# A change to a kernel

A Trainium2 kernel in raw Bass. Each change is traced through the code before it is run; then its result is given, and at the end why.

## The inputs

From the reference program:

~~~python
D_MODEL = 2048
BATCH = 1
SEQ = 256
DEPTH = 1
CHUNK = 64
D_MIX = D_MODEL
NORM_EPS = 1e-6
DSA_WIDTH = D_MIX // 2
DSA_HEAD_DIM = 128
DSA_HEADS = DSA_WIDTH // DSA_HEAD_DIM
IDX_HEADS = 16
IDX_DIM = 64
TOPK_MAX = 256
ROPE_THETA = 10000.0
RWKV_WIDTH = D_MIX - DSA_WIDTH
RWKV_HEAD_DIM = 64
RWKV_HEADS = RWKV_WIDTH // RWKV_HEAD_DIM
DECAY_LORA = 64
AICL_LORA = 64
GATE_LORA = 160
GN_EPS = 64e-5
N_GROUPS = 4
EXPERTS_PER_GROUP = 4
N_EXPERTS = N_GROUPS * EXPERTS_PER_GROUP
TOP_K_IN_GROUP = 2
D_EXPERT = 512
DSA_SPLITS = (DSA_WIDTH, DSA_WIDTH, DSA_WIDTH, IDX_HEADS * IDX_DIM, IDX_DIM, IDX_HEADS)
RWKV_SPLITS = (RWKV_WIDTH, DECAY_LORA, RWKV_WIDTH, RWKV_WIDTH, AICL_LORA, GATE_LORA)
DSA_COLS = sum(DSA_SPLITS)
RWKV_COLS = sum(RWKV_SPLITS)
IN_COLS = DSA_COLS + RWKV_COLS
A_HEADS = 8
A_EXPAND = 128
A_HEAD_V = 128
A_WIDTH = A_HEADS * A_EXPAND
A_CHUNK = 16
B_GROUPS = ((128, 1), (512, 4), (2048, 16))
B_HEADS_PER_GROUP = 4
B_HEAD_DIM = 64
C_WIDTH = 768
def setup_inputs(seed=0):
    out = dict(first_inputs(seed))
    for name, value in second_inputs(seed + 1).items():
        if name != "x":
            out[name + "_2"] = value
    return out
def setup_inputs(seed=0):
    import zlib
    import numpy as np
    out = dict(_drawn_inputs(seed))
    spreads = {}
    factors = {'q_gain': 7.277,
     'k_gain': 8.0,
     'k_k': 22.336,
     'k_a': 3.0,
     'ln_x_w': 6.824,
     'ln_x_b': 26.91,
     'b_route_group': 8.0,
     'b_route_expert': 29.315,
     'rel_bias_2': 49.662,
     'mix_norm_pre_2': 5.194,
     'mix_norm_post_2': 86.251,
     'b_gate_2': 37.926,
     'hgrn_norm_w_2': 53.989,
     'conv_b_2': 64.0,
     'conv_ln_g_2': 200.0,
     'conv_ln_b_2': 200.0,
     'mlp_norm_pre_2': 21.656,
     'mlp_norm_post_2': 88.651,
     'g_ffn': 4.797}
    for name, (base, spread) in spreads.items():
        noise = np.random.default_rng([zlib.crc32(name.encode()), seed]).standard_normal(out[name].shape)
        drawn = base * np.exp(spread * noise) if base else spread * noise
        out[name] = __import__('jax').numpy.asarray(drawn.astype(out[name].dtype))
    for name, factor in factors.items():
        out[name] = (out[name] * factor).astype(out[name].dtype)
    return out
~~~

## The kernel

This version passes the check below. Parts that the changes do not touch are left out, as marked.

~~~python
from contextlib import ExitStack
import numpy as np
import concourse.bass as bass
from concourse import mybir
F32 = mybir.dt.float32
F32R = mybir.dt.float32r
U32 = mybir.dt.uint32
ALU = mybir.AluOpType
ACT = mybir.ActivationFunctionType
AX = mybir.AxisListType
P = 128
D = 2048
S = 256
T = S // P
KT = D // P
RING = 8
FEW = 4
KC = 4
NB = 512
HD, NH = 128, 8
IH, ID = 16, 64
AW = NH * HD
RH, RN = 16, 64
TOPK = 64
QCH = 64
LW, LA, LG = 64, 64, 160
# ... lines 27 to 34 left out
GH, GK = 8, 128
GW = GH * GK
BH, BD = 12, 64
# ... lines 38 to 40 left out
CT = CW // P
# ... lines 42 to 65 left out
        block = u // (2 * h) == w // (2 * h)
# ... lines 67 to 104 left out
def over(ap, axis, n):
    a = ap.unsqueeze(axis)
    shape = list(a.shape)
    shape[axis] = n
    return a.broadcast_to(shape)
class Steps:
    def __init__(self, engine, sem):
        self.engine, self.sem, self.n = engine, sem, 0
# ... lines 113 to 117 left out
class Ring:
    def __init__(self, nc, sem, buf):
        self.buf = buf
        self.full = [sem(f"slot{i}_full") for i in range(RING)]
        self.free = [sem(f"slot{i}_free") for i in range(RING)]
        self.loads, self.uses = [0] * RING, [0] * RING
# ... lines 124 to 126 left out
    def load(self, sp, slot, src, k, cols=NB, view=None):
        sp.wait_ge(self.free[slot], k)
        dst = (self.buf if view is None else view)[:, slot, :, 0:cols]
        sp.dma_start(dst, src).then_inc(self.full[slot], 16)
    def first(self, sp, src, slots=RING, begin=0, view=None):
        for j in range(begin, slots):
            ap = src(0, j)
            self.load(sp, j, ap, self.loads[j] + 1, ap.shape[-1], view)
            self.loads[j] += 1
    def rest(self, sp, src, iters, body, slots=RING):
# ... lines 137 to 147 left out
    def done(self, engine, j, i, body, slots=RING):
        engine.wait_ge(self.free[j % slots], i * (body // slots) + (self.uses[j % slots] + j // slots + 2))
    def used(self, iters, body, slots=RING):
        for n in range(slots):
            self.uses[n] += iters * body // slots
class Split:
    HALF = KC // 2
    def __init__(self, stage, ring, act, body, ready=None, slots=RING, width=NB, view=None):
        self.view = ring.buf if view is None else view
        self.ring, self.act, self.body, self.nc = ring, act, body, stage.chip.nc
        self.ready, self.slots = ready is not None, slots
        self.w = [stage.sb(f"w_{n}", [P, 4, self.HALF, width], F32R) for n in ("hi", "lo")]
        self.a = ready if self.ready else [stage.sb(f"a_{n}", [P, KT, S], F32R) for n in ("hi", "lo")]
        self.hi_done, self.lo_done, self.half_used, self.act_hi, self.act_lo = (
            stage.sem(n) for n in ("hi_done", "lo_done", "half_used", "act_hi", "act_lo"))
    def parts(self, k, t):
        tt = slice(t * P, (t + 1) * P)
        return self.a[0][:, k, tt], self.a[1][:, k, tt]
    def begin_scalar(self, sc, cols=lambda j: NB):
        for q in range(4):
            ks = slice(q * KC, (q + 1) * KC)
            self.nc.scalar.copy(self.a[0][:, ks], self.act[:, ks]).then_inc(self.act_hi, 1)
            if q < 2:
                self.hi(sc, q, 0, cols(q))
    def begin_vector(self, ve, cols=lambda j: NB):
        for q in range(4):
            ks = slice(q * KC, (q + 1) * KC)
            ve.wait_ge(self.act_hi, q + 1)
            self.nc.vector.tensor_tensor(self.a[1][:, ks], self.act[:, ks], self.a[0][:, ks].bitcast(F32),
                                         ALU.subtract).then_inc(self.act_lo, 1)
            if q < 2:
                self.lo(ve, q, 0, cols(q))
    def begin_tensor(self, pe):
        pe.sem_inc(self.half_used, 2)
    def part_hi(self, q):
        ks = slice(q * KC, (q + 1) * KC)
        self.nc.scalar.copy(self.a[0][:, ks], self.act[:, ks]).then_inc(self.act_hi, 1)
    def part_lo(self, ve, q):
        ks = slice(q * KC, (q + 1) * KC)
        ve.wait_ge(self.act_hi, q + 1)
        self.nc.vector.tensor_tensor(self.a[1][:, ks], self.act[:, ks], self.a[0][:, ks].bitcast(F32),
                                     ALU.subtract).then_inc(self.act_lo, 1)
    def chunks(self, make, engine, i, first, last, cols=lambda j: NB):
        for j in range(first, last):
            make(engine, j, i, cols(j))
# ... lines 193 to 196 left out
    def done(self, engine, j, i=0):
        self.ring.done(engine, j, i, self.body, self.slots)
    def half_done(self, engine, j):
        engine.wait_ge(self.half_used, j + 3)
    def hi_half(self, sc, j, half, i, cols=NB):
        ring, slot = self.ring, j % self.slots
# ... lines 203 to 210 left out
    def hi(self, sc, j, i, cols=NB):
        for half in range(2):
            self.hi_half(sc, j, half, i, cols)
    def lo_half(self, ve, j, half, i, cols=NB):
# ... lines 215 to 218 left out
    def lo(self, ve, j, i, cols=NB):
        for half in range(2):
            self.lo_half(ve, j, half, i, cols)
    def use_half(self, pe, j, half, out, parts, k0, first, last, cols=NB, tiles=T, i=0):
        pe.wait_ge(self.lo_done, self._halves(j, half, i))
        for k in range(self.HALF):
            kk = half * self.HALF + k
# ... lines 226 to 233 left out
    def use(self, pe, j, i, out, parts, k0, first, last, cols=NB, tiles=T):
        if not self.ready:
            pe.wait_ge(self.act_lo, k0 // KC + 1)
        for half in range(2):
            self.use_half(pe, j, half, out, parts, k0, first and half == 0, last and half == 1, cols, tiles, i)
# ... lines 239 to 244 left out
def inverse_root(nc, step, x, y, tmp, asked, rooted):
    step.engine.sem_inc(asked, 1)
    step.engine.wait_ge(rooted, 1)
    step(nc.vector.reciprocal(y, y))
    step(nc.vector.tensor_tensor(tmp, y, y, ALU.mult))
    step(nc.vector.tensor_tensor(tmp, tmp, x, ALU.mult))
    step(nc.vector.tensor_scalar(tmp, tmp, -0.5, 1.5, ALU.mult, ALU.add))
    step(nc.vector.tensor_tensor(y, y, tmp, ALU.mult))
def root(nc, x, y, asked, rooted):
    nc.scalar.wait_ge(asked, 1)
    nc.scalar.activation(y, x, ACT.Sqrt).then_inc(rooted, 1)
class Chip:
    def __init__(self, nc, ctx, dram):
        self.nc, self.dram = nc, dram
        self.psum = ctx.enter_context(nc.psum_tensor("psum", [P, 8, 512], F32))
        self.const = ctx.enter_context(nc.sbuf_tensor("const", [P, MAIN], F32))
        self.ring = Ring(nc, lambda n: ctx.enter_context(nc.semaphore(n)),
                         ctx.enter_context(nc.sbuf_tensor("ring", [P, RING, KC, NB], F32)))
        self.cols = ctx.enter_context(nc.sbuf_tensor("cols", [P, P], F32))
        self.warm = ctx.enter_context(nc.sbuf_tensor("warm", [P, 1], F32))
    def c(self, name):
        at, n = COL[name]
        return self.const[:, at:at + n]
    def warm_root(self):
        self.nc.scalar.activation(self.warm[:], self.c("ones")[:, 0:1], ACT.Sqrt)
class Stage:
    def __init__(self, chip, name):
        self.chip, self.name, self.ctx, self.sems = chip, name, ExitStack(), []
# ... lines 273 to 280 left out
    def sb(self, name, shape, dt=F32):
        return self.ctx.enter_context(self.chip.nc.sbuf_tensor(f"{self.name}_{name}", shape, dt))
    def sem(self, name):
        self.sems.append(self.chip.nc.alloc_semaphore(f"{self.name}_{name}"))
        return self.sems[-1]
# ... lines 286 to 294 left out
def load_parameters(chip, x, y, sums, zero, first_weights):
    nc, ring, d = chip.nc, chip.ring, chip.dram
    with Stage(chip, "par") as st:
        rows = st.sb("rows", [P, P])
        loaded, rows_in, turned, cleared = (st.sem(n) for n in ("loaded", "rows_in", "turned", "cleared"))
        x_in = [st.sem(f"x_in{t}") for t in range(T)]
        with nc.Block() as block:
            @block.sync
            def _(sp):
                src = d["x"][0].rearrange("(t p) n -> t p n", p=P)
                for t in range(T):
                    sp.dma_start(x[:, t], src[t]).then_inc(x_in[t], 16)
                ring.first(sp, first_weights, 3, 0, ring.packed(W1, FEW))
            @block.tensor
            def _(pe):
                for slot in range(RING):
                    pe.sem_inc(ring.free[slot], 1)
                pe.wait_ge(loaded, 16)
                pe.wait_ge(rows_in, 16 * len(CC))
                nc.tensor.transpose(chip.psum[:, 0, 0:NPAR], rows[0:NPAR, :],
                                    chip.c("ident")[0:NPAR, 0:NPAR]).then_inc(turned, 1)
            @block.vector
            def _(ve):
                nc.vector.memset(zero, 0.0).then_inc(cleared, 1)
                ve.wait_ge(turned, 1)
                nc.vector.tensor_copy(chip.cols[:, 0:NPAR], chip.psum[:, 0, 0:NPAR]).then_inc(cleared, 1)
# ... lines 321 to 333 left out
class Normed:
    def __init__(self, chip, st, x, y, sums, out, gain, shift=None):
        self.chip, self.x, self.y, self.sums, self.out, self.gain, self.shift = chip, x, y, sums, out, gain, shift
        self.mean, self.rs, self.tmp = (st.sb(f"n_{n}", [P, T]) for n in ("mean", "rs", "tmp"))
        self.dve, self.asked, self.rooted, self.scaled, self.turned, self.left, self.left2 = (
            st.sem(f"n_{n}") for n in ("dve", "asked", "rooted", "scaled", "turned", "left", "left2"))
        self.groups = KT // 2
    def bank(self, g):
        return self.chip.psum[:, 2 + g % 6]
    def root(self):
        root(self.chip.nc, self.mean[:], self.rs[:], self.asked, self.rooted)
    def factors(self, ve):
        nc, step = self.chip.nc, Steps(ve, self.dve)
# ... lines 347 to 350 left out
        at = slice(q * NB, (q + 1) * NB)
# ... lines 352 to 395 left out
class Modulation:
    def __init__(self, chip, ctx):
        nc = chip.nc
        self.chip, self.used, self.loaded, self.left, self.start = chip, 0, 0, 0, 0
        self.row = ctx.enter_context(nc.sbuf_tensor("ada_row", [P, NB], F32))
        self.copied, self.stored = (ctx.enter_context(nc.semaphore(f"ada_{n}")) for n in ("copied", "stored"))
        at = CC["c_2"][0]
        self.c = lambda k: chip.cols[:, at + k:at + k + 1].broadcast_to([P, 32])
        self.bank = lambda part: chip.psum[:, 7]
    def source(self, i, j):
        part, k = divmod(self.loaded + j, KT)
        w = self.chip.dram["w_ada_2"][0]
        return w[k * P:(k + 1) * P, part * D:(part + 1) * D].rearrange("p (b n) -> p b n", n=NB)
# ... lines 409 to 414 left out
    def spare_sync(self, sp):
        for j in range(self.SPARE):
# ... lines 417 to 419 left out
            sp.dma_start(self.tiles[j % 2], self.source(0, j)).then_inc(self.filled[j % 2], 16)
# ... lines 421 to 434 left out
    def spare_scalar(self, sc):
        for part in range(self.SPARE // KT):
            yield self.spare_tick(part * KT + KT - 1) + 1
            sc.wait_ge(self.spent, part * KT + KT)
            self.row_out(sc)
    def spared(self):
        self.used = self.loaded = self.SPARE
    def begin(self):
        ring = self.chip.ring
        self.loads, self.uses, self.start = list(ring.loads), list(ring.uses), self.loaded
        self.loaded += RING
    def end(self, upto):
        ring, n = self.chip.ring, (upto - self.start) // RING
        ring.loads, ring.uses = [x + n - 1 for x in self.loads], [x + n for x in self.uses]
    def load(self, sp, upto):
        for j in range(self.loaded, upto):
            self.chip.ring.load(sp, j % RING, self.source(0, 0), self.loads[j % RING] + (j - self.start) // RING)
            self.loaded += 1
    def use(self, pe, n):
        ring, nc = self.chip.ring, self.chip.nc
        for j in range(self.used, self.used + n):
            part, k = divmod(j, KT)
# ... lines 457 to 467 stand in the diff
        self.row_out(sc)
    def row_out(self, sc):
        part, nc = self.left, self.chip.nc
        if part:
            sc.wait_ge(self.stored, 16 * part)
        nc.scalar.copy(self.row[:], self.bank(part)).then_inc(self.copied, 1)
        sc.wait_ge(self.copied, part + 1)
        to = self.chip.dram["mod"][0, part * D:(part + 1) * D].rearrange("(b n) -> b n", n=NB)
        sc.dma_start(to, self.row[0:P:32]).then_inc(self.stored, 16)
# ... lines 477 to 483 stand in the diff
    R0 = K0 + AW
    CUR = R0 + AW
    Q, H = RH // 2, QCH
    SLOT = T * RH
    QUARTERS, LEVELS = 4, 5
    FILLS = LEVELS * QUARTERS
    half = lambda i: slice(H * i, H * i + H)
# ... lines 491 to 512 stand in the diff
        arT = part(0, 2).rearrange("p (j q s) -> p j q s", j=2, q=Q)
        aT, rT, bT, kT = (tokens_of(part(i)) for i in range(4))
        five = lambda a: a.rearrange("p (t h q c) -> p t h q c", t=T, h=2, q=Q)
        flat = lambda a: a.rearrange("p t n -> p (t n)")
        ABt, N_, AkT, RkT, NT = part(4), part(5), part(6), part(7), flat(sig_w[:])
        RbT = r.rearrange("p t (h q c) -> p t h q c", h=2, q=Q)
        X, Av, v, v_prev, Ga, mu_v = part(0), part(0), part(2), part(3), part(3), flat(state[:])
        tall = lambda a: a.rearrange("p (t n) -> p t n", t=T)
# ... lines 521 to 525 left out
        (small_in, ups_in, gup_in, k_in, rows_in, r_in, rk_in, masks_in, v_in, dve, pool_dve, ones_in, mixed, small,
         turned, made, sig, asked, rooted, cum, gate_left, lam_made, exps, act, ready) = (st.sem(n) for n in (
# ... lines 528 to 535 left out
        at = lambda r0, a, n: d["proj1"][r0:r0 + S, DSA_COLS + a:DSA_COLS + a + n].rearrange("(t p) n -> p t n", p=P)
        mu_of = lambda a, n: row(d["rwkv_shift_mix"][:, a:a + n])
        with nc.Block() as block:
            @block.sync
            def _(sp):
# ... lines 541 to 544 left out
                sp.dma_start(cur[:, :, K0:K0 + AW], at(1, AW + LW, AW)).then_inc(k_in, 16)
                sp.dma_start(prev[:, :, K0:K0 + AW], at(0, AW + LW, AW)).then_inc(k_in, 16)
                sp.dma_start(mu[:, K0:K0 + AW], mu_of(AW + LW, AW)).then_inc(k_in, 16)
                sp.dma_start(ups[0:LW, 0], d["w_decay_up"][0]).then_inc(ups_in, 16)
                sp.dma_start(ups[0:LA, 1], d["w_aicl_up"][0]).then_inc(ups_in, 16)
                sp.dma_start(ups[LW:LW + 1, 0], d["w0"]).then_inc(ups_in, 16)
                sp.dma_start(ups[LA:LA + 1, 1], d["a0"]).then_inc(ups_in, 16)
                sp.dma_start(rows[:, 0], row(d["k_k"])).then_inc(rows_in, 16)
                sp.dma_start(rows[:, 1], row(d["k_a"])).then_inc(rows_in, 16)
                sp.dma_start(gup[:], d["w_gate_lora_up"][0, 0:P]).then_inc(gup_in, 16)
                sp.dma_start(gup2[:], d["w_gate_lora_up"][0, P:LG]).then_inc(gup_in, 16)
                sp.dma_start(cur[:, :, R0:R0 + AW], at(1, 0, AW)).then_inc(r_in, 16)
                sp.dma_start(prev[:, :, R0:R0 + AW], at(0, 0, AW)).then_inc(r_in, 16)
                sp.dma_start(mu[:, R0:R0 + AW], mu_of(0, AW)).then_inc(r_in, 16)
                sp.dma_start(rows[:, 2], row(d["r_k"].rearrange("a h c -> a (h c)"))).then_inc(rk_in, 16)
# ... lines 560 to 564 left out
            def _(po):
                step = Steps(po, pool_dve)
                nc.gpsimd.memset(low[LW:LW + 1, 0:2], 1.0).then_inc(ones_in, 1)
                po.wait_ge(masks_in, 16)
                eye = over(mask("rw_ident"), 1, SLOT)
                po.wait_ge(ready, 3)
# ... lines 571 to 732 left out
            def _(pe):
# ... lines 734 to 736 left out
                        mm = nc.tensor.transpose(bank[0:n, j, t * P:(t + 1) * P], cur[:, t, at_:at_ + n], chip.c("ident"))
# ... lines 738 to 894 left out
                for c in range(2 * T):
# ... lines 896 to 921 left out
                    if s_bank is not None:
                        for q in range(Q):
                            for hp in range(2):
                                mm = nc.tensor.matmul(bank[half(hp), s_bank, q * RN:(q + 1) * RN], Wa[half(hp), c, q, 0],
                                                      s_in[half(hp), q * RN:(q + 1) * RN], start=False, stop=q == Q - 1)
                        mm.then_inc(sd, 1)
                    for q in range(Q):
                        for hp in range(2):
# ... lines 930 to 1024 stand in the diff
    def __init__(self, chip, st):
        self.d = chip.dram
        self.w, self.b = st.sb("w", [P, KT, NG + NE]), st.sb("b", [P, NG + NE])
        self.masks = st.sb("masks", [P, NCONST - RT0])
        self.w_in, self.b_in, self.masks_in = (st.sem(n) for n in ("w_in", "b_in", "masks_in"))
    def load(self, sp):
        w, b, d = self.w, self.b, self.d
        sp.dma_start(w[:, :, 0:NG], d["w_route_group"][0].rearrange("(k p) n -> p k n", p=P)).then_inc(self.w_in, 16)
        sp.dma_start(w[:, :, NG:], d["w_route_expert"][0].rearrange("(k p) n -> p k n", p=P)).then_inc(self.w_in, 16)
        sp.dma_start(b[:, 0:NG], row(d["b_route_group"])).then_inc(self.b_in, 16)
        sp.dma_start(b[:, NG:], row(d["b_route_expert"])).then_inc(self.b_in, 16)
        sp.dma_start(self.masks[:], d["consts"][:, RT0:NCONST]).then_inc(self.masks_in, 16)
def normed_parts(chip, name, x, y, parts, gain, ada, inputs):
    nc, bank = chip.nc, chip.psum
    with Stage(chip, name) as st:
        mean, scale, tmp = st.sb("mean", [P, T]), st.sb("scale", [P, T]), st.sb("tmp", [P, T])
        summed, dve, asked, rooted, scaled, turned, hi_made, lo_made = (
            st.sem(n) for n in ("summed", "dve", "asked", "rooted", "scaled", "turned", "hi_made", "lo_made"))
        groups = KT // 2
        src = lambda k: bank[:, k // 2 % 4, k % 2 * S:(k % 2 + 1) * S]
        with nc.Block() as block:
            @block.sync
            def _(sp):
                inputs.load(sp)
                ada.load(sp, 96)
            @block.scalar
            def _(sc):
                for t in range(T):
                    nc.scalar.activation(y[:, t], x[:, t], ACT.Square, accum_out=mean[:, t:t + 1]).then_inc(summed, 1)
                root(nc, mean[:], scale[:], asked, rooted)
                for g in range(groups):
                    sc.wait_ge(turned, g + 1)
                    for k in (2 * g, 2 * g + 1):
                        ins = nc.scalar.activation(parts[0][:, k], src(k), ACT.Identity, scale=gain[:, k:k + 1])
                    ins.then_inc(hi_made, 1)
# ... lines 1060 to 1074 left out
            def _(pe):
                ada.use(pe, 8)
                pe.wait_ge(scaled, T)
                for g in range(groups):
                    if g >= 4:
                        pe.wait_ge(lo_made, g - 3)
                    for q in range(2 * T):
                        k, t = 2 * g + q // T, q % T
                        mm = nc.tensor.transpose(bank[:, g % 4, q * P:(q + 1) * P], y[:, t, k * P:(k + 1) * P],
                                                 chip.c("ident"))
                    mm.then_inc(turned, 1)
class Routing:
    def __init__(self, ctx, nc):
        sb = lambda n, s, dt=F32: ctx.enter_context(nc.sbuf_tensor(f"rt_{n}", s, dt))
        self.parts = [sb(f"a_{n}", [P, KT, S], F32R) for n in ("hi", "lo")]
        self.slot_parts = [sb(f"s_{n}", [P, KT, SLOTS], F32R) for n in ("hi", "lo")]
        self.order = sb("order", [P, NG], mybir.dt.int32)
        self.share, self.slot_share = sb("share", [P, T, EPG]), sb("slot_share", [P, NG, EPG])
def expert_chunk(sp, rt, source):
    n_up, one, last = 8, 12, len(ROUNDS) - 1
# ... lines 1095 to 1106 left out
def route(chip, y, rt, back, gain, ada, inputs, source):
    nc, d, bank = chip.nc, chip.dram, chip.psum
    N = NG + NE
    with Stage(chip, "route") as st:
        w, b, masks, w_in, b_in, masks_in = inputs.w, inputs.b, inputs.masks, inputs.w_in, inputs.b_in, inputs.masks_in
        w_parts = [st.sb(f"w_{n}", [P, KT, N], F32R) for n in ("hi", "lo")]
# ... lines 1113 to 1120 left out
        place, mine, where = st.sb("place", [P, T]), st.sb("mine", [P, T]), st.sb("where", [P, T, NG])
        ahead, orders = st.sb("ahead", [P, T, NG]), st.sb("orders", [P, NG])
        slots = st.sb("slots", [P, T, SLOTS], F32R)
        exact = slots[:].bitcast(F32)
        y_hi, y_lo = (st.sb(f"y_{n}", [P, T, D], F32R) for n in ("hi", "lo"))
# ... lines 1126 to 1134 left out
        spare = (5, 6, 7, 0)
# ... lines 1136 to 1138 left out
            def _(sp):
                sp.wait_ge(ordered, 1)
                chip.ring.first(sp, expert_chunk(sp, rt, source))
# ... lines 1142 to 1296 left out
ROUNDS = ((1, 0), (1, 1), (1, 2), (0, 0), (1, 3), (2, 0), (2, 1), (0, 1),
          (2, 2), (2, 3), (3, 0), (0, 2), (3, 1), (3, 2), (3, 3), (0, 3))
def experts(chip, x1, rt, back, he, sums, ada, mod, modc, squares, source, next_weights):
    nc, ring, bank, d = chip.nc, chip.ring, chip.psum, chip.dram
    n_up, one = 8, 12
    last = len(ROUNDS) - 1
    body = len(ROUNDS) * one
# ... lines 1304 to 1306 left out
    rows = lambda s: P if rank(s) == 0 else CAP[rank(s)]
    low = lambda s, b: (4 if b % 2 == 0 else 6) if rank(s) == 0 else 4 + b
    ends = lambda s: rank(s) > 0 and ROUNDS[s][1] == EPG - 1
    with Stage(chip, "moe") as st:
        split = Split(st, ring, None, body, ready=rt.parts)
        heT = [st.sb(f"heT_{n}", [P, KC, S], F32R) for n in ("hi", "lo")]
        n_mod = 6 * KT
        mod_rows, mod_bias = (mod[0:n_mod, n * P:(n + 1) * P] for n in range(2))
        mod_in, mod_dve, mod_turned, mod_made, squared = (
            st.sem(n) for n in ("mod_in", "mod_dve", "mod_turned", "mod_made", "squared"))
        act_done, he_done, turned, heT_hi, heT_lo, added, placed, returned = (
            st.sem(n) for n in ("act_done", "he_done", "turned", "heT_hi", "heT_lo", "added", "placed", "returned"))
        def parts(s):
# ... lines 1320 to 1328 left out
            def _(sp):
                chunk = expert_chunk(sp, rt, source)
                sp.wait_ge(ada.stored, 16 * 6)
                sp.dma_start(mod_rows, d["mod"][0:1].rearrange("a (r p) -> (a r) p", p=P)).then_inc(mod_in, 16)
                sp.dma_start(mod_bias, d["b_ada_2"].rearrange("a (r p) -> (a r) p", p=P)).then_inc(mod_in, 16)
                ring.rest(sp, chunk, 1, body)
                ring.first(sp, next_weights, FEW)
# ... lines 1336 to 1378 left out
                nc.tensor.transpose(bank[:, 7, 0:n_mod], mod_rows, chip.c("ident")[0:n_mod, 0:n_mod]).then_inc(mod_turned, 1)
# ... lines 1380 to 1493 left out
    nc, ring, bank, d = chip.nc, chip.ring, chip.psum, chip.dram
    flat = act[:].rearrange("p (t k) s -> p t (k s)", t=T)
    gate, bias, at_row = flat[:, 0], flat[:, 1], slice(part * D, (part + 1) * D)
# ... lines 1497 to 1499 left out
    body, last = one * per, SLICES - 1
    rounds, left = divmod(last, per)
    pair = lambda b: 4 if b % 2 == 0 else 6
    base = lambda e: n_up + e * one
    at = lambda i, e, step, first: i * (per * step) + (e * step + first)
    with Stage(chip, "mlp") as st:
        split = Split(st, ring, act, body)
        n_sums = st.sb("n_sums", [P, T, 2])
        norm = Normed(chip, st, x, out, n_sums[:], act, gain, shift)
# ... lines 1509 to 1513 left out
        heT = [st.sb(f"heT_{n}", [P, KC, S], F32R) for n in ("hi", "lo")]
        act_done, he_done, turned, heT_hi, heT_lo, added = (
            st.sem(n) for n in ("act_done", "he_done", "turned", "heT_hi", "heT_lo", "added"))
        weight, squares, warm = st.sb("weight", [P, D]), st.sb("squares", [P, T, D // NB]), st.sb("warm", [P, 1])
        ss, rs, nt = (st.sb(n, [P, T]) for n in ("ss", "rs", "nt"))
        rows_in, dve, squared, asked, rooted, summed, stored = (
            st.sem(n) for n in ("rows_in", "dve", "squared", "asked", "rooted", "summed", "stored"))
# ... lines 1521 to 1563 left out
                def step(i, e):
                    up(i, base(e))
                    down(i, e, base(e) + n_up)
                    pe.wait_ge(added, at(i, e, 4, 4))
                    turn_he(i, e)
# ... lines 1569 to 1586 left out
                def step(i, e):
                    turned_hi(i, e)
                    hi(i, base(e), 2, 6)
                    f(i, e, base(e) + 3)
                    hi(i, base(e), 6, one + 2)
# ... lines 1592 to 1636 left out
                def step(i, e):
                    turned_lo(i, e)
                    lo(i, base(e), 2, n_up + 2)
                    f(i, e)
                    for b in range(4):
                        lo(i, base(e), n_up + 2 + b, n_up + 3 + b)
                        add(i, e, b, base(e) + n_up + b)
# ... lines 1644 to 1693 left out
        mm = nc.tensor.transpose(bank[:, q * P:(q + 1) * P], x, ident)
# ... lines 1695 to 1699 left out
        self.now, self.parts = 0, [[part, next(part)] for part in parts]
# ... lines 1701 to 1705 left out
    def rest(self):
        while any(due is not None for _, due in self.parts):
            self()
class Rooms:
    def __init__(self, chip, st):
        self.slots = chip.ring.buf[:, FEW:].rearrange("p s k n -> p (s k n)")
# ... lines 1712 to 1721 left out
        self.chip = chip
# ... lines 1723 to 1747 left out
        nc, step = self.chip.nc, Steps(ve, self.dve)
# ... lines 1749 to 1762 left out
        self.chip, self.start, self.stored = chip, start, stored
# ... lines 1764 to 1766 left out
        self.a, self.sq = tiled(rooms.slot(1, 0, T * CW), CW), tiled(rooms.slot(1, 0, CT * S), S)
# ... lines 1768 to 1775 left out
        self.end = start + self.TAPS + 2 * CK
# ... lines 1777 to 1784 left out
        for x, at in ((self.a, self.C0), (self.g, self.C0 + CW)):
            sp.dma_start(x, d["proj2"][:, at:at + CW].rearrange("(t p) n -> p t n", p=P)).then_inc(self.ag_in, 16)
    def tensor(self, pe, bias):
        chip, nc, bank = self.chip, self.chip.nc, self.chip.psum
# ... lines 1789 to 1808 left out
        nc, bank = self.chip.nc, self.chip.psum
# ... lines 1810 to 1824 left out
        nc, bank, acc, step = self.chip.nc, self.chip.psum, self.acc, Steps(ve, self.dve)
# ... lines 1826 to 1832 left out
        n, done = step.n, CT // 2
# ... lines 1834 to 1849 left out
        step.n = n
# ... lines 1851 to 1870 left out
        self.chip, self.yT, self.start, self.stored = chip, yT, start, stored
        heads = lambda a: tiled(a, S)
# ... lines 1873 to 1878 left out
        self.z, self.o, self.sq = self.kh, wide(qh), wide(kh)
# ... lines 1880 to 2463 left out
                def product(i, b):
                    x = mg.gate[i % 2][b]
                    nc.vector.tensor_tensor(x, x, bank[:, of_span(b)], ALU.mult).then_inc(mg.used, 1)
                def leave(b):
                    split.done(ve, (WO0 + b) * KC + KC - 1)
                    at = slice(b * NB, (b + 1) * NB)
                    for t in range(T):
                        nc.vector.tensor_tensor(mg.merged[:, t, at], bank[:, of_span(b % 3).start + t], mg.row[:, at],
                                                ALU.mult).then_inc(mg.left, 1)
# ... lines 2473 to 2526 left out
class SparseAttention:
# ... lines 2528 to 2673 left out
        def leave(g):
            sc.wait_ge(self.turned, g + 1 if g < IH // 4 else g + 2)
            nc.scalar.copy(self.turn_of(g)[1], wide(4 + g % 3)).then_inc(self.left, 1)
# ... lines 2677 to 2755 left out
    def vector(self, ve):
# ... lines 2757 to 2788 left out
        def admit(t):
            for c in range(2):
                lo, adm = c * QCH, (2 * t + c + 1) * QCH
# ... lines 2792 to 2853 left out
def first_stream(chip, pool, sums, qkT, actT, gain, weights, dst, first_row, ada):
# ... lines 2855 to 2857 left out
    rows = dst[first_row:first_row + S].rearrange("(t p) (b n) -> b p t n", p=P, n=W1)
    pair = lambda n: slice(n % 2 * T, n % 2 * T + T)
    tiles = lambda a: a.rearrange("p (t n) -> p t n", t=T)
    flat = ring.buf[:].rearrange("p s k n -> p (s k n)")
    with Stage(chip, "in1") as st:
        split = Split(st, ring, actT, body, slots=FEW, width=W1, view=ring.packed(W1, FEW))
        norm = Normed(chip, st, tiles(pool[:, 0:T * D]), tiles(pool[:, T * D:]), sums, actT, gain)
# ... lines 2865 to 2873 left out
        with nc.Block() as block:
# ... lines 2875 to 2910 left out
            def _(sc):
# ... lines 2912 to 2921 left out
                for j in range(body):
                    n, c = divmod(j, KC)
                    for half in range(2):
# ... lines 2925 to 2928 left out
                        if c == KC - 1 and half == 1:
# ... lines 2930 to 2932 left out
                            nc.scalar.copy(out[:, n % 2], bank[:, pair(n), 0:W1]).then_inc(evicted, 1)
# ... lines 2934 to 2951 left out
def load_order(d):
    win, wout = weight_blocks(d["w_in"][0], W1), weight_blocks(d["w_out"][0], NB)
    gate = d["w_e_gate"][0].rearrange("e (c k p) n -> e c p k n", p=P, k=KC)
# ... lines 2955 to 2987 left out
def program(nc, d):
    src = load_order(d)
    with ExitStack() as ctx:
        chip = Chip(nc, ctx, d)
        gain = lambda n: chip.cols[:, CC[n][0]:CC[n][0] + KT]
        actT = ctx.enter_context(nc.sbuf_tensor("actT", [P, KT, S], F32))
        ada = Modulation(chip, ctx)
        with Stage(chip, "pro") as st:
            pool, qkT, sums0 = st.sb("pool", [P, 2 * T * D]), st.sb("qkT", [P, 2 * NH * S]), st.sb("sums", [P, T, 1])
# ... lines 2997 to 3005 stand in the diff
        with ExitStack() as moe:
            rt = Routing(moe, nc)
            y = actT[:].rearrange("p (t k) s -> p t (k s)", t=T)
            with Stage(chip, "rin") as rin:
                inputs = RouteInputs(chip, rin)
                normed_parts(chip, "norm_ffn", x1, y, rt.parts, gain("g_ffn"), ada, inputs)
                he, sums = y[:, 0, 0:T * FE].rearrange("p (t n) -> p t n", t=T), y[:, 1]
                back = y[:, 0, T * FE:T * FE + (NG - 1) * S].rearrange("p (r s) -> p r s", s=S)
                ada.end(96)
                route(chip, y, rt, back, gain("g_ffn"), ada, inputs, src["moe"])
            experts(chip, x1, rt, back, he, sums, ada, y[:, 0, D - 2 * P:], modc, squares, src["moe"], src["stream"])
# ... lines 3017 to 3030 left out
def declare(nc, arrays):
# ... lines 3032 to 3035 left out
    d["proj2"] = nc.dram_tensor("proj2", (S, IN2), F32, kind="Internal").ap()
    d["bias_rows"] = nc.dram_tensor("bias_rows", (BH, P, BVEC), F32, kind="Internal").ap()
# ... lines 3038 to 3055 left out
~~~

## The check

Each version is built for the chip and then run in the instruction-level simulator with its race detector on. The run must end, and the outputs must be finite and agree with the reference within bounds. A version can fail by a data race, a semaphore race, a deadlock, NaN or inf, wrong values, a read of memory that it has not written, or a refusal by the build. The simulator fills memory that was never written with NaN and refuses most reads of bytes that still belong to an earlier tile.

## Change 1, to the kernel above

~~~diff
--- before.py
+++ after.py
@@ -457,11 +457,14 @@
             if k == 0 and part:
                 pe.wait_ge(self.copied, part)
             pe.wait_ge(ring.full[j % RING], 16 * (self.uses[j % RING] + (j - self.start) // RING + 1))
-            for b in range(4):
-                mm = nc.tensor.matmul(self.bank(part)[32 * b:32 * b + 32], self.c(k), ring.buf[:, j % RING, b],
-                                      start=(k == 0), stop=(k == KT - 1))
-            mm.then_inc(ring.free[j % RING], 1)
+            self.product(pe, j, ring.buf[:, j % RING]).then_inc(ring.free[j % RING], 1)
         self.used += n
+    def product(self, pe, j, tile):
+        part, k = divmod(j, KT)
+        for b in range(4):
+            mm = self.chip.nc.tensor.matmul(self.bank(part)[32 * b:32 * b + 32], self.c(k), tile[:, b],
+                                            start=(k == 0), stop=(k == KT - 1))
+        return mm
     def leave(self, sc):
         last = self.left * KT + KT - 1
         sc.wait_ge(self.chip.ring.free[last % RING], self.uses[last % RING] + (last - self.start) // RING + 2)
@@ -477,7 +480,7 @@
         self.left += 1
 def row(ap):
     return ap.partition_broadcast(P).rearrange("p a n -> p (a n)")
-def rwkv(chip, mixT, ada, next_weights):
+def rwkv(chip, mixT, x1, vt, bonus, ada):
     nc, d, bank = chip.nc, chip.dram, chip.psum
     W0, A0, G0 = 0, LW, LW + LA
     K0 = LW + LA + LG
@@ -491,22 +494,24 @@
     heads = lambda a: a.rearrange("p t (h c) -> p t h c", h=RH)
     with Stage(chip, "rw") as st:
         cur = st.sb("cur", [P, T, CUR])
-        sig_w, rate, gate, kk = (st.sb(n, [P, T, AW]) for n in ("sig_w", "rate", "gate", "kk"))
-        pool_ = st.sb("pool", [P, 8 * 2048])
+        sig_w, rate = (st.sb(n, [P, T, AW]) for n in ("sig_w", "rate"))
+        kk, gate = (x1[:, t].rearrange("p (t n) -> p t n", t=T) for t in range(T))
+        pool_ = st.sb("pool", [P, 7 * 2048])
         state = st.sb("state", [P, 2, Q * RN])
         masks = st.sb("masks", [P, HG0 - RW0])
-        bonus, norm, stat, newton = (st.sb(n, [P, T, RH]) for n in ("bonus", "norm", "stat", "newton"))
+        norm, stat, newton = (st.sb(n, [P, T, RH]) for n in ("norm", "stat", "newton"))
         lam = st.sb("lam", [P, Q, 2 * T])
         mask = lambda n: masks[:, COL[n][0] - RW0:COL[n][0] - RW0 + H]
-        part = lambda i, n=1: pool_[:, 2048 * i:2048 * (i + n)]
+        place = (0, 1, None, 2, 3, 4, 5, 6)
+        part = lambda i, n=1: vt[:] if i == 2 else pool_[:, 2048 * place[i]:2048 * (place[i] + n)]
         r, k = cur[:, :, R0:R0 + AW], cur[:, :, K0:K0 + AW]
         y = mixT[:, NH:].rearrange("p k s -> p (k s)").rearrange("p (t n) -> p t n", t=T)
         prev = pool_[:, 0:T * CUR].rearrange("p (t n) -> p t n", t=T)
         mu = pool_[:, T * CUR:(T + 1) * CUR]
-        rows = pool_[:, 8192:8192 + 3 * AW].rearrange("p (j n) -> p j n", j=3)
-        gup, gup2 = pool_[:, 11264:11264 + AW], pool_[0:LG - P, 12288:12288 + AW]
-        low = pool_[:, 13312:13312 + 4 * S].rearrange("p (j s) -> p j s", j=4)
-        ups = pool_[:, 14336:14336 + 2 * AW].rearrange("p (j n) -> p j n", j=2)
+        rows = pool_[:, 7168:7168 + 3 * AW].rearrange("p (j n) -> p j n", j=3)
+        gup, gup2 = vt[:, 0:AW], vt[0:LG - P, AW:2 * AW]
+        low = pool_[:, 10240:10240 + 4 * S].rearrange("p (j s) -> p j s", j=4)
+        ups = pool_[:, 11264:11264 + 2 * AW].rearrange("p (j n) -> p j n", j=2)
         tmp = rk = y
         grow, fall = sig_w, part(7).rearrange("p (t n) -> p t n", t=T)
         tokens_of = lambda a: a.rearrange("p (q s) -> p q s", q=Q)
@@ -930,95 +935,140 @@
                             mm = nc.tensor.matmul(bank[half(cp), y_bank + hp, q * RN:(q + 1) * RN], Wa[half(hp), c, q, 1],
                                                   s_in[half(hp), q * RN:(q + 1) * RN], start=False, stop=q == Q - 1)
                     mm.then_inc(yo, 1)
-        sq, v = kk, tall(v)
-        lnr = part(4).rearrange("p (j n) -> p j n", j=2)
-        rows_in, dve, asked, rooted, ready, turned, left = (
-            st.sem(n) for n in ("rows_in4", "dve4", "asked4", "rooted4", "ready4", "turned4", "left4"))
+ORDER_OUT = [(0, 0), (0, 1), (1, 0), (1, 1), (0, 2), (0, 3), (1, 2), (1, 3)] + [(b, c) for b in (2, 3) for c in range(KC)]
+def mix_output(chip, mixT, x1, vt, bonus, ada, weights, next_weights):
+    nc, d, ring, bank = chip.nc, chip.dram, chip.ring, chip.psum
+    body, turns_at, spare = len(ORDER_OUT), 3, 8
+    heads = lambda a: a.rearrange("p t (h c) -> p t h c", h=RH)
+    tall = lambda a: a.rearrange("p (t n) -> p t n", t=T)
+    y = tall(mixT[:, NH:].rearrange("p k s -> p (k s)"))
+    sq, gate, v = tall(x1[:, 0]), tall(x1[:, 1]), tall(vt[:])
+    pair = lambda b: slice((b % 2) * T, (b % 2) * T + T)
+    last = lambda b: max(j for j, at in enumerate(ORDER_OUT) if at[0] == b)
+    spare_slot = lambda n: FEW + n % FEW
+    ada.end(72)
+    with Stage(chip, "wout") as st:
+        split = Split(st, ring, mixT, body, slots=FEW)
+        lnr = st.sb("lnr", [P, 2, AW])
+        norm, stat, newton = (st.sb(n, [P, T, RH]) for n in ("norm", "stat", "newton"))
+        x_in, left, rows_in, dve, centred, squared, asked, rooted, ready, turned, moved = (
+            st.sem(n) for n in ("x_in", "left", "rows_in", "dve", "centred", "squared", "asked", "rooted", "ready",
+                                "turned", "moved"))
         with nc.Block() as block:
             @block.sync
             def _(sp):
                 sp.dma_start(lnr[:, 0], row(d["ln_x_w"])).then_inc(rows_in, 16)
                 sp.dma_start(lnr[:, 1], row(d["ln_x_b"])).then_inc(rows_in, 16)
-                ada.load(sp, 80)
-                ada.end(80)
-                chip.ring.first(sp, next_weights)
+                for j in range(body):
+                    b, c = ORDER_OUT[j]
+                    if j == spare:
+                        sp.wait_ge(turned, 4)
+                        sp.dma_start(x1[:], d["x"][0].rearrange("(t p) n -> p t n", p=P)).then_inc(x_in, 16)
+                    ring.load(sp, j % FEW, weights(0, b * KC + c), ring.loads[j % FEW] + j // FEW + 1)
+                    if j < spare:
+                        s = spare_slot(j)
+                        ring.load(sp, s, ada.source(0, j), ring.loads[s] + j // FEW + 1)
+                for s in range(RING):
+                    ring.loads[s] += (body if s < FEW else spare) // FEW
+                ada.loaded += spare
+                for s in (4, 5, 6, 7, 0, 1, 2, 3):
+                    ring.load(sp, s, next_weights(0, s), ring.loads[s] + 1)
+                    ring.loads[s] += 1
+            @block.tensor
+            def _(pe):
+                def turn_rows():
+                    pe.wait_ge(ready, 1)
+                    for g in range(4):
+                        if g == 3:
+                            pe.wait_ge(moved, 1)
+                        for q in range(4):
+                            kt, t = 2 * g + q // T, q % T
+                            mm = nc.tensor.transpose(bank[:, 4 + g % 3, q * P:(q + 1) * P], sq[:, t, kt * P:(kt + 1) * P],
+                                                     chip.c("ident"))
+                        mm.then_inc(turned, 1)
+                ada.use(pe, 8)
+                split.begin_tensor(pe)
+                for j in range(body):
+                    b, c = ORDER_OUT[j]
+                    if j == turns_at:
+                        turn_rows()
+                    if c == 0 and b >= 2:
+                        pe.wait_ge(left, b - 1)
+                    split.use(pe, j, 0, lambda t, b=b: bank[:, pair(b).start + t], split.parts,
+                              c * KC, c == 0, c == KC - 1)
+                    if j < spare:
+                        s = spare_slot(j)
+                        pe.wait_ge(ring.full[s], 16 * (ring.uses[s] + j // FEW + 1))
+                        ada.product(pe, ada.used + j, ring.buf[:, s]).then_inc(ring.free[s], 1)
+            @block.scalar
+            def _(sc):
+                hi = lambda first, end: split.chunks(split.hi, sc, 0, first, end)
+                for q in range(2):
+                    split.part_hi(q)
+                sc.wait_ge(centred, 1)
+                nc.scalar.activation(sq, y, ACT.Square).then_inc(squared, 1)
+                hi(0, 1)
+                root(nc, stat[:], norm[:], asked, rooted)
+                hi(1, 5)
+                for g in range(4):
+                    sc.wait_ge(turned, g + 1)
+                    nc.scalar.copy(mixT[:, NH + 2 * g:NH + 2 * g + 2],
+                                   bank[:, 4 + g % 3].rearrange("p (k s) -> p k s", k=2)).then_inc(moved, 1)
+                for q in range(2, KC):
+                    sc.wait_ge(moved, 2 * q)
+                    split.part_hi(q)
+                hi(5, spare + 3)
+                s = spare_slot(spare - 1)
+                sc.wait_ge(ring.free[s], ring.uses[s] + spare // FEW + 1)
+                ada.row_out(sc)
+                hi(spare + 3, body)
             @block.vector
             def _(ve):
                 step = Steps(ve, dve)
+                lo = lambda first, end: split.chunks(split.lo, ve, 0, first, end)
+                def leave(b):
+                    split.done(ve, last(b))
+                    n = slice(b * NB, (b + 1) * NB)
+                    nc.vector.tensor_tensor(x1[:, :, n], x1[:, :, n], bank[:, pair(b)], ALU.add).then_inc(left, 1)
                 step(nc.vector.tensor_reduce(stat[:], heads(y), AX.X, ALU.add))
                 step(nc.vector.tensor_scalar(stat[:], stat[:], 1.0 / RN, None, ALU.mult))
-                step(nc.vector.tensor_tensor(heads(y), heads(y), over(stat[:], 3, RN), ALU.subtract))
-                step(nc.vector.tensor_tensor(sq[:], y, y, ALU.mult))
-                step(nc.vector.tensor_reduce(stat[:], heads(sq[:]), AX.X, ALU.add))
+                nc.vector.tensor_tensor(heads(y), heads(y), over(stat[:], 3, RN), ALU.subtract).then_inc(centred, 1)
+                split.part_lo(ve, 0)
+                ve.wait_ge(squared, 1)
+                step(nc.vector.tensor_reduce(stat[:], heads(sq), AX.X, ALU.add))
                 step(nc.vector.tensor_scalar(stat[:], stat[:], 1.0 / RN, 64e-5, ALU.mult, ALU.add))
-                inverse_root(nc, step, stat[:], norm[:], newton[:], asked, rooted)
-                step(nc.vector.tensor_tensor(heads(v), heads(v), over(bonus[:], 3, RN), ALU.mult))
+                ve.sem_inc(asked, 1)
+                lo(0, 1)
+                split.part_lo(ve, 1)
+                ve.wait_ge(rooted, 1)
+                step(nc.vector.reciprocal(norm[:], norm[:]))
+                step(nc.vector.tensor_tensor(newton[:], norm[:], norm[:], ALU.mult))
+                step(nc.vector.tensor_tensor(newton[:], newton[:], stat[:], ALU.mult))
+                step(nc.vector.tensor_scalar(newton[:], newton[:], -0.5, 1.5, ALU.mult, ALU.add))
+                step(nc.vector.tensor_tensor(norm[:], norm[:], newton[:], ALU.mult))
                 step(nc.vector.tensor_tensor(heads(y), heads(y), over(norm[:], 3, RN), ALU.mult))
+                lo(1, 2)
                 ve.wait_ge(rows_in, 32)
                 step(nc.vector.tensor_tensor(y, y, over(lnr[:, 0], 1, T), ALU.mult))
                 step(nc.vector.tensor_tensor(y, y, over(lnr[:, 1], 1, T), ALU.add))
+                lo(2, 3)
+                step(nc.vector.tensor_tensor(heads(v), heads(v), over(bonus[:], 3, RN), ALU.mult))
                 step(nc.vector.tensor_tensor(y, y, v, ALU.add))
-                step(nc.vector.tensor_tensor(sq[:], y, gate[:], ALU.mult))
-                ve.sem_inc(ready, 1)
-            @block.tensor
-            def _(pe):
-                ada.use(pe, 16)
-                pe.wait_ge(ready, 1)
-                for g in range(4):
-                    for q in range(4):
-                        kt, t = 2 * g + q // T, q % T
-                        mm = nc.tensor.transpose(bank[:, g, q * P:(q + 1) * P], sq[:, t, kt * P:(kt + 1) * P], chip.c("ident"))
-                    mm.then_inc(turned, 1)
-            @block.scalar
-            def _(sc):
-                root(nc, stat[:], norm[:], asked, rooted)
-                ada.leave(sc)
-                for g in range(4):
-                    sc.wait_ge(turned, g + 1)
-                    nc.scalar.copy(mixT[:, NH + 2 * g:NH + 2 * g + 2], bank[:, g].rearrange("p (k s) -> p k s", k=2)).then_inc(left, 1)
-def square_product(chip, st, act, weights, next_weights, load, begin, leave):
-    ring, bank = chip.ring, chip.psum
-    body = KT // KC * (D // NB)
-    left = st.sem("left")
-    split = Split(st, ring, act, body)
-    pair = lambda b: slice((b % 2) * T, (b % 2) * T + T)
-    with chip.nc.Block() as block:
-        @block.sync
-        def _(sp):
-            load(sp)
-            ring.rest(sp, weights, 1, body)
-            if next_weights is not None:
-                ring.first(sp, next_weights)
-        @block.tensor
-        def _(pe):
-            split.begin_tensor(pe)
-            for j in range(body):
-                b, c = divmod(j, KC)
-                if c == 0 and b >= 2:
-                    pe.wait_ge(left, b - 1)
-                split.use(pe, j, 0, lambda t, b=b: bank[:, pair(b).start + t], split.parts,
-                          c * KC, c == 0, c == KC - 1)
-        @block.scalar
-        def _(sc):
-            split.begin_scalar(sc)
-            split.chunks(split.hi, sc, 0, 2, body)
-        @block.vector
-        def _(ve):
-            split.begin_vector(ve)
-            begin(ve)
-            for b in range(D // NB):
-                split.chunks(split.lo, ve, 0, b * KC + 2, min(b * KC + KC + 2, body))
-                ring.done(ve, b * KC + KC - 1, 0, body)
-                leave(slice(b * NB, (b + 1) * NB), bank[:, pair(b)]).then_inc(left, 1)
-    ring.used(1, body)
-def mix_output(chip, mixT, x1, weights, next_weights):
-    nc, d = chip.nc, chip.dram
-    with Stage(chip, "wout") as st:
-        x_in = st.sem("x_in")
-        def load_x(sp):
-            sp.dma_start(x1[:], d["x"][0].rearrange("(t p) n -> p t n", p=P)).then_inc(x_in, 16)
-        square_product(chip, st, mixT, weights, next_weights, load_x, lambda ve: ve.wait_ge(x_in, 16),
-                       lambda n, pair: nc.vector.tensor_tensor(x1[:, :, n], x1[:, :, n], pair, ALU.add))
+                nc.vector.tensor_tensor(sq, y, gate, ALU.mult).then_inc(ready, 1)
+                lo(3, 5)
+                for q in range(2, KC):
+                    split.part_lo(ve, q)
+                for j in range(5, body + 2):
+                    if j < body:
+                        lo(j, j + 1)
+                    if j - 2 in [last(b) for b in range(D // NB)]:
+                        if j - 2 == last(0):
+                            ve.wait_ge(x_in, 16)
+                        leave(ORDER_OUT[j - 2][0])
+        ring.used(1, body, FEW)
+        for s in range(FEW, RING):
+            ring.uses[s] += spare // FEW
+        ada.used += spare
 CAP, AT = (0, P, 86, 64), (0, 0, P, P + 86)
 SLOTS = AT[3] + CAP[3]
 class RouteInputs:
@@ -2997,9 +3047,11 @@
             tiles = lambda n: pool[:, n * T * D:(n + 1) * T * D].rearrange("p (t n) -> p t n", t=T)
             load_parameters(chip, tiles(0), tiles(1), sums0, qkT[0:1, 0:RW_COLS], src["win"])
             first_stream(chip, pool, sums0[:], qkT, actT, gain("g_mix"), src["win"], d["proj1"], 1, ada)
-        rwkv(chip, actT, ada, src["wout"])
         x1 = ctx.enter_context(nc.sbuf_tensor("x1", [P, T, D], F32))
-        mix_output(chip, actT, x1, src["wout"], ada.source)
+        with Stage(chip, "rws") as st:
+            vt, bonus = st.sb("vt", [P, T * AW]), st.sb("bonus", [P, T, RH])
+            rwkv(chip, actT, x1, vt, bonus, ada)
+            mix_output(chip, actT, x1, vt, bonus, ada, src["wout"], ada.source)
         ada.begin()
         modc = ctx.enter_context(nc.sbuf_tensor("modc", [P, 6 * KT], F32))
         squares = ctx.enter_context(nc.sbuf_tensor("squares", [P, T, D // NB], F32))
~~~

### Trace

1. Hunks in order.
- `Modulation.use`: the four matmuls into `bank(part)` (bank 7) move into `product(pe, j, tile)`.
- `rwkv` signature: gains `x1, vt, bonus`, loses `next_weights`.
- `rwkv` buffers: `kk, gate` become `x1[:, 0]`, `x1[:, 1]`. `pool_` shrinks to 7·2048 and `part(2)` becomes `vt`. `rows`, `low`, `ups` get new offsets; `gup, gup2` move into `vt`; `bonus` comes from outside.
- The rwkv tail and `square_product` are replaced by a new `mix_output`. It touches ring slots 0–3 (weights), slots 4–7 (ada), banks 0–3, 4–6 and 7, and `mixT`, `x1`, `vt`, `lnr`. Its semaphores include `centred, squared, ready, turned, moved, left, x_in`.
- `program`: `x1` is allocated before `rwkv`; stage "rws" holds `vt` and `bonus`.

2. Pool offsets. K0 = 288, R0 = 1312, CUR = 2336. `prev` is 0:4672, `mu` 4672:7008, `rows` 7168:10240, `low` 10240:11264, `ups` 11264:13312, all inside 14336 and disjoint. `part(7)` is `place` 6, 12288:14336. Before, `ups` was all of part 7; now it covers the first half of part 7 and the second half of part 6. `rows` now spans the second half of part 4 and part 5; `low` lies in part 6; `gup` lies in part 2 (`v`). The waits that order these reuses stand in lines 571–894, which are left out. Space in `rwkv` does not grow: `x1` adds 16 KiB, `kk` and `gate` give up 16 KiB, and `vt` takes the pool's lost 8 KiB.

3. Ada counts. The removed block ran `ada.use(pe, 16)` up to `ada.end(80)`, so `used` was 64 on entry. `ada.end(72)` needs `loaded` = 72 on entry; a ring start of 64 with `loaded += RING` gives that, and other starts depend on left-out loads. `ada.use(pe, 8)` covers j = 64..71 (part 4, k = 0..7). The spare products cover `ada.used + j` = 72..79 (k = 8..15, `stop` at 79). In the sync block `ada.source(0, j)` gives 72 + j, then `loaded` = 80 and `next_weights` gives 80..87. `ada.begin()` then sets start = 80 and loaded = 88, matching the later `ada.load(sp, 96)` and `ada.end(96)`.

4. Ring counters. Let U be loads = uses per slot after `end(72)`; free reaches U+1 once chunks 64..71 are consumed. Slot 0 loads for j = 0, 4, 8, 12 wait for free ≥ U+1..U+4, one release each. Spare slot 4 waits U+1 at j = 0 and U+2 at j = 4. PE waits `full[s] ≥ 16·(U + j//4 + 1)`, which matches. ScalarE waits `free[7] ≥ uses + 8//4 + 1` = U+3, reached only by product j = 7, the last, since matmuls complete in program order. The final loads wait U+3 (slots 4–7) and U+5 (slots 0–3); both are reachable.

5. Banks. Transposes use banks 4, 5, 6, 4. Does g = 3 overwrite bank 4 unread? `pe.wait_ge(moved, 1)` closes it. Ada owns bank 7 alone. Blocks 0 and 1 accumulate in banks 0–1 and 2–3, so their interleaving shares no bank. Blocks 2 and 3 wait `left ≥ 1` and `left ≥ 2`; last(0) = 5 and last(1) = 7, so `leave(0)` runs at loop j = 7 and `leave(1)` at j = 9, before chunks 8 and 12 need them.

6. Deadlock. `half_used` starts at 2 and `w` holds four halves; the exact wait is in left-out lines 203–210, and the passing order has hi running two chunks ahead. PE runs chunks 0–2, then `turn_rows` needs `ready`, which VectorE gives after `lo(2, 3)` and before `lo(3, 5)`. ScalarE's `hi(1, 5)`: chunk 4 needs chunk 2 used, which precedes `turn_rows`. The load of chunk 4 needs slot 0 released by chunk 0. ScalarE then waits `turned`, which PE gives. Chunk 4 is (0, 2) and waits `act_lo ≥ 3`, given after the copies. `hi(5, 11)`: chunk 10 needs load 10, behind SP's `turned ≥ 4` (already met), and chunk 8 used, which follows product 7. No cycle forms.

7. `mixT` upper half. `y` is rewritten by the copies after `turned`, which follows `ready`, which follows VectorE's last read of `y`. `part_hi(2)` reads k 8..11, written by g = 0, 1, and waits `moved ≥ 4`... the line is `sc.wait_ge(moved, 2 * q)` with q in 2, 3. That gives `moved ≥ 4` for q = 2 and `moved ≥ 6` for q = 3.

8. How often is `moved` incremented? Its only increment is `.then_inc(moved, 1)` on the copy inside `for g in range(4)`: four increments of 1. The semaphore is new in this stage and ends at 4. For q = 2 the wait is met after the fourth copy. For q = 3, `sc.wait_ge(moved, 6)` can never be met. This corrects step 6: no cycle forms, but ScalarE stops here on every schedule. `part_hi(3)` never runs, so `act_hi` stays 3. VectorE blocks in `part_lo(ve, 3)` on `act_hi ≥ 4`, and PE blocks at chunk 5, (0, 3), on `act_lo ≥ 4`.

9. Does anything fail before that point? VectorE's subtract into `heads(y)` increments `centred`, not `dve`. ScalarE's Square waits `centred`; VectorE waits `squared` before reducing `sq`, so its later `y` accesses follow both. `ve.sem_inc(asked, 1)` follows a `step`, as in `inverse_root`; the body of `Steps` is left out. `rooted` orders `norm`. Square writes `sq` = `x1[:, 0]`, last used as `kk` in an earlier block; the final write of `sq` follows the stepped reduce. `gate`, `v` and `bonus` are written in left-out lines under the same tensors `x1`, `vt`, `bonus`. The DMA of x into `x1` waits `turned ≥ 4`, after the last read of `sq` and, through `ready`, of `gate`; `x_in` guards the first `leave`. `part_hi(0)` and `part_hi(1)` read k 0..7, disjoint from `y`. Each VectorE `leave` has one PSUM input.

10. Weighing. The unmeetable `sc.wait_ge(moved, 6)` is certain on every schedule from the printed lines. The overlaps moved in step 2 could race earlier, in `rwkv`, but their waits are not printed and no fault can be shown there. The forecast is a hang in `mix_output`, with ScalarE stuck at q = 3.

Verdict before the run: it deadlocks (chance of passing: 2 in 100).

### Result

The version deadlocked.

~~~text
DeadlockException: Deadlock detected!
simulate(): machine quiescent with 13 timeline(s) still parked — deadlock:
  The program has branches, so an instruction said to be still to come may never run.
  Core 0: ACT is stuck at I-8328 (TensorCopy, kernel.py:184): wout_moved (Sem233) is 4 and must be >= 6. Everything found on this core that adds to it has run; ACT I-8324 (TensorCopy, kernel.py:1015) is the last in program order.
  Core 0: DVE is stuck at I-8452 (TensorTensor, kernel.py:188): wout_act_hi (Sem221) is 3 and must be >= 4. ACT I-8328 (TensorCopy, kernel.py:184) would add 1, but ACT is stuck at it.
  Core 0: PE is stuck at I-7971 (EventSemaphore, just before kernel.py:231): wout
~~~

## Trying a fix

Step 8 found this fault: ScalarE's line names `wout_moved`, 4 after the last of four copies, against the 6 asked at q = 3; VectorE's line has `wout_act_hi` at 3 of 4. Each copy fills two k tiles, so part q needs 2 * q - 2 copies.

~~~diff
--- before.py
+++ after.py
@@ -1016,5 +1016,5 @@
                                    bank[:, 4 + g % 3].rearrange("p (k s) -> p k s", k=2)).then_inc(moved, 1)
                 for q in range(2, KC):
-                    sc.wait_ge(moved, 2 * q)
+                    sc.wait_ge(moved, 2 * q - 2)
                     split.part_hi(q)
                 hi(5, spare + 3)
~~~

The waits become 2 for q = 2, covering tiles 8 to 11 from g = 0 and 1, and 4 for q = 3, covering tiles 12 to 15 from g = 2 and 3. Both are reachable, and the uncounted copies follow the counted ones on ScalarE. The main risk is a fault never reached before: chunks 5 to 15, the `x_in` wait, the spare row and the ring counts of later stages. Their printed counts agree, so a pass is likely. Chance of passing: 86 in 100.

The patched version passed the check.

The run confirms that waits for 2 and 4 are reachable and that the code behind them, chunks 5 to 15 and the later stages included, passes the check; the patched version was not run on a chip. The patch cures the fault: each part still follows the copies it reads. It adds no order and gives up no overlap or part of the change. The printed lines show no second place to mend.

## Why change 1 failed

A wait must name a count that its increments reach and that covers the producer. The rule comes from the code: `part_hi(q)` reads four k tiles of `mixT`, and each copy writes two. Before the change the copies stood in an earlier block, in `rwkv`, and `begin_scalar` split `mixT` in the next one, so no count on these copies was needed there.

A chip would hang too; the Trainium skill, Debugging Trainium Hangs, names unsatisfiable semaphore waits as a cause of hangs.

The trace in hindsight. Step 8 decided it: four increments against a wait for 6. Step 6's "No cycle forms" is literally true but walked past that wait; step 8 caught it. Step 8's stop for PE also follows from the code: `lo(3, 5)` and `part_lo(ve, 2)` complete, so chunk 4 runs, and chunk 5, (0, 3), waits for `act_lo` to reach 4. Steps 2, 3, 6 and 9 rested on left-out lines; the patched version differs only in this wait and passes, so those doubts close for the simulator.

To carry over. When a change adds a wait whose value is computed from a loop index, evaluate it at the last index and compare it with the total number of increments of that semaphore, and with the count at which the bytes to be read are written.
